# A change to a kernel

A Trainium2 kernel in raw Bass. Each change is traced through the code before it is run; then its result is given, and at the end why.

## The inputs

From the reference program:

~~~python
D_MODEL = 1024
BATCH = 1
SEQ = 512
DEPTH = 1
DEC_BATCH = 1
DEC_SEQ = 32
PAST_LEN = 1024
CHUNK = 64
LEFT_CHUNKS = 8
ATT_WINDOW = LEFT_CHUNKS * CHUNK
A_HEADS = 8
A_HEAD_DIM = 64
A_WIDTH = A_HEADS * A_HEAD_DIM
REL_CLIP = 128
R_HEADS = 4
R_KEY_DIM = 128
R_VAL_DIM = 128
R_WIDTH = R_HEADS * R_VAL_DIM
ROPE_BASE = 10000.0
D_FF = 4 * D_MODEL
NORM_EPS = 1e-6
GN_EPS = 1e-6
IN_SPLITS = (A_WIDTH, A_WIDTH, A_WIDTH, R_HEADS * R_KEY_DIM, R_HEADS * R_KEY_DIM, R_WIDTH, R_WIDTH, D_MODEL, D_MODEL)
IN_COLS = sum(IN_SPLITS)
IN_OFFSETS = tuple(int(o) for o in np.cumsum(IN_SPLITS)[:-1])
kernel_name = 'chunkband_relbias_attn_retention_hybrid_step'
_drawn_inputs = setup_inputs
def setup_inputs(seed: int = 0) -> dict:
    key = jax.random.key(seed)
    ks = jax.random.split(key, 18)
    def nrm(k, shape, scale):
        return scale * jax.random.normal(k, shape, jnp.float32)
    cache_len = min(ATT_WINDOW, PAST_LEN)
    return {
        'x_prompt': nrm(ks[0], (BATCH, SEQ, D_MODEL), 1.0),
        'x_sample': nrm(ks[1], (DEC_BATCH, DEC_SEQ, D_MODEL), 1.0),
        'cache_attn_k': nrm(ks[2], (DEPTH, DEC_BATCH, cache_len, A_HEADS, A_HEAD_DIM), 1.0),
        'cache_attn_v': nrm(ks[3], (DEPTH, DEC_BATCH, cache_len, A_HEADS, A_HEAD_DIM), 1.0),
        'state_retention': nrm(ks[4], (DEPTH, DEC_BATCH, R_HEADS, R_KEY_DIM, R_VAL_DIM), 1.0),
        'norm_mix_pre': 1.0 + nrm(ks[5], (DEPTH, D_MODEL), 0.05),
        'w_in': nrm(ks[6], (DEPTH, D_MODEL, IN_COLS), D_MODEL ** -0.5),
        'rel_bias_table': nrm(ks[7], (DEPTH, A_HEADS, 2 * REL_CLIP + 1), 0.5),
        'w_attn_out': nrm(ks[8], (DEPTH, A_WIDTH, D_MODEL), A_WIDTH ** -0.5),
        'w_ret_out': nrm(ks[9], (DEPTH, R_WIDTH, D_MODEL), R_WIDTH ** -0.5),
        'w_o': nrm(ks[10], (DEPTH, D_MODEL, D_MODEL), D_MODEL ** -0.5),
        'norm_mix_post': 1.0 + nrm(ks[11], (DEPTH, D_MODEL), 0.05),
        'norm_ffn_pre': 1.0 + nrm(ks[12], (DEPTH, D_MODEL), 0.05),
        'w_ff_up': nrm(ks[13], (DEPTH, D_MODEL, D_FF), D_MODEL ** -0.5),
        'w_ff_down': nrm(ks[14], (DEPTH, D_FF, D_MODEL), D_FF ** -0.5),
        'norm_ffn_post': 1.0 + nrm(ks[15], (DEPTH, D_MODEL), 0.05),
    }
def setup_inputs(seed=0):
    import zlib
    import numpy as np
    out = dict(_drawn_inputs(seed))
    spreads = {}
    factors = {}
    for name, (base, spread) in spreads.items():
        noise = np.random.default_rng([zlib.crc32(name.encode()), seed]).standard_normal(out[name].shape)
        drawn = base * np.exp(spread * noise) if base else spread * noise
        out[name] = jnp.asarray(drawn.astype(out[name].dtype))
    for name, factor in factors.items():
        out[name] = (out[name] * factor).astype(out[name].dtype)
    return out
~~~

## The kernel

This version passes the check below. Parts that the changes do not touch are left out, as marked.

~~~python
from contextlib import ExitStack
import concourse.bass as bass
import numpy as np
from concourse import mybir
D = 1024
P = 128
KT = D // P
SEQ, DEC = 512, 32
T = SEQ + DEC
HALF = T // 2
TILES = [(0, P), (P, P), (2 * P, P), (3 * P, P), (SEQ, DEC)]
AH, AD = 8, 64
PAIRS = AH // 2
CACHE = 512
RH, RD = 4, 128
# ... lines 16 to 18 left out
EPS = 1e-6
IN_COLS = 5632
D_FF = 4 * D
STAGE = 2 * P
RC = 136
NEG = -1.0e30
Z_AQ, Z_AK, Z_AV, Z_GATE, Z_SPARE, Z_RQ, Z_RK, Z_RV, Z_RG, Z_SLOTS = 0, 4, 8, 4, 12, 20, 24, 28, 32, 36
def shape_constants():
    f = np.float32
    ident = np.eye(P, dtype=f)
    flip = np.ascontiguousarray(ident[::-1])
# ... lines 30 to 35 left out
    rope = np.zeros((P, 2, T), f)
    rope[:half, 0] = rope[half:, 0] = cos
    rope[half:, 1] = -sin
    rope[:half, 1] = sin
    decay = np.zeros((P, RH, RC), f)
# ... lines 41 to 50 stand in the diff
class Order:
    def __init__(self, eng, sem):
        self.eng, self.sem, self.base, self.n = eng, sem, 0, 0
    def after(self, ins):
        ins.then_inc(self.sem, 1)
        self.n += 1
        self.eng.wait_ge(self.sem, self.base + self.n)
    def flatten(self):
        self.base, self.n = self.base + self.n, 0
    def body(self, i, per):
        self.start = self.base
        self.base, self.n, self.per = self.start + i * per, 0, per
    def leave(self, count):
        assert self.n == self.per, (self.n, self.per)
        self.base, self.n = self.start + count * self.per, 0
def build(nc, a, outs):
    fp, fr = mybir.dt.float32, mybir.dt.float32r
    ALU, ACT, AX = mybir.AluOpType, mybir.ActivationFunctionType, mybir.AxisListType
    ctx = ExitStack()
    with ctx:
        def sem(name):
            return ctx.enter_context(nc.semaphore(name))
# ... lines 73 to 76 left out
        def place(name, shape, dtype=fp, at=None):
            size = 4 * int(np.prod(shape[1:]))
            size += -size % 32
            where = top[0] if at is None else at
            if at is None:
                top[0] += size
                assert top[0] <= first + arena_bytes, (name, top[0] - first - arena_bytes)
            ends[name] = where + size
            return nc.alloc_sbuf_tensor_at(name, shape, dtype, offset=where)
        ends = {}
        xT = place("xT", [P, KT, T])
        act_hi = place("act_hi", [P, KT, T], fr)
        act_lo = place("act_lo", [P, KT, T], fr)
        w_raw = place("w_raw", [P, 2, KT, STAGE])
        w_hi = place("w_hi", [P, 2, KT, P], fr)
        w_lo = place("w_lo", [P, 2, KT, P], fr)
        rstd = place("rstd", [P, T])
        sqsum = place("sqsum", [P, T])
# ... lines 95 to 100 stand in the diff
        mid_hi = place("mid_hi", [P, KT, T], fr, at=z_at + 4 * T * Z_RQ)
        mid_lo = place("mid_lo", [P, KT, T], fr, at=z_at + 4 * T * (Z_RQ + KT))
        y_mix = place("y_mix", [P, KT, T], at=z_at + 4 * T * Z_GATE)
        y_ffn = place("y_ffn", [P, KT, T], at=z_at + 4 * T * (Z_GATE + KT))
        y_out = place("y_out", [P, 5, D], at=z_at + 4 * T * Z_RQ)
        x_nat = place("x_nat", [P, 5, D], at=z_at)
        hankel = place("hankel", [P, AH, 2 * P], at=z_at + 4 * T * Z_RQ)
# ... lines 108 to 116 stand in the diff
        v_cache = place("v_cache", [P, 4, P])
        q_pad = place("q_pad", [P, 2, T])
        k_pair = place("k_pair", [P, T])
# ... lines 120 to 124 left out
        att_nat = place("att_nat", [P, 5, P])
        neg_max = place("neg_max", [P, 8])
        row_sum = place("row_sum", [P, 8])
# ... lines 128 to 137 stand in the diff
        rope_a = place("rope_a", [P, T])
        rope_b = place("rope_b", [P, T])
        rk_nat = place("rk_nat", [P, 5, P])
# ... lines 141 to 156 left out
        relu = place("relu", [P, 2, T])
        relu2 = place("relu2", [P, 2, T])
        acc = [ctx.enter_context(nc.psum_tensor(f"acc{i}", [P, 2, 512], fp)) for i in range(2)]
# ... lines 160 to 174 stand in the diff
        scores_mm, max_ready, probs_ready = sem("scores_mm"), sem("max_ready"), sem("probs_ready")
# ... lines 176 to 182 stand in the diff
        ret_n_ready, ret_tr, retT_ready, state_out = sem("ret_n_ready"), sem("ret_tr"), sem("retT_ready"), sem("state_out")
        in_hi, in_lo, gates_ready, merge_ready, mid_hi_r, mid_lo_r = (
            sem("in_hi"), sem("in_lo"), sem("gates_ready"), sem("merge_ready"), sem("mid_hi_ready"), sem("mid_lo_ready"))
        sq_ready, sq_added = sem("sq_ready"), sem("sq_added")
        scaled_ready, x1_ready, h2_hi, h2_lo = sem("scaled_ready"), sem("x1_ready"), sem("h2_hi"), sem("h2_lo")
        relu2_ready, f_hi, f_lo = sem("relu2_ready"), sem("f_hi"), sem("f_lo")
# ... lines 189 to 195 stand in the diff
        def evacuated(eng, g, j):
            eng.wait_ge(acc_free, 4 * g + j + 3)
        w_in_v = a["w_in"].rearrange("(k p) n -> p k n", p=P)
# ... lines 199 to 209 left out
        def x_psum(t):
            n = TILES[t][1]
            if t in (0, 1):
                return acc[t][:].rearrange("p n (k c) -> p (n k) c", k=4)
            if t in (2, 3):
                return wk[:, 1024 * (t - 2):1024 * (t - 1)].rearrange("p (k c) -> p k c", k=KT)
            return acc[0][:, 0, 0:KT * n].rearrange("p (k c) -> p k c", k=KT)
# ... lines 217 to 219 left out
        def _(sp):
            for t, (s, n) in enumerate(TILES):
                src = a["x_prompt"][0, s:s + n, :] if t < 4 else a["x_sample"][0]
                sp.dma_start(x_nat[0:n, t, :], src).then_inc(x_in[t], 16)
            def load(buf, src_a, src_b, col):
                sp.dma_start(w_raw[:, buf, 0:4, :], src_a[:, :, bass.ds(col, STAGE)]).then_inc(w_in_sem[buf], 16)
                sp.dma_start(w_raw[:, buf, 4:8, :], src_b[:, :, bass.ds(col, STAGE)]).then_inc(w_in_sem[buf], 16)
            def load_body(g, src_a, src_b, col):
# ... lines 228 to 235 stand in the diff
                load_body(i + G_MERGE, w_ao_v, w_ro_v, 512 * i)
            with sp.Fori(0, 2) as i:
                load_body(i + G_WO, w_o_v[:, 0:4], w_o_v[:, 4:8], 512 * i)
# ... lines 239 to 244 left out
            for m in range(KT):
                sp.wait_ge(out_nat[m % 2], m // 2 + 1)
                cols = slice(P * m, P * m + P)
                sp.dma_start(outs["y_prompt"][0].rearrange("(t p) c -> p t c", p=P)[:, :, cols], y_out[:, 0:4, cols]).then_inc(y_stored, 16)
                sp.dma_start(outs["y_sample"][0][:, cols], y_out[0:DEC, 4, cols]).then_inc(y_stored, 16)
            sp.wait_ge(y_stored, 32 * KT)
        @block.gpsimd
# ... lines 252 to 262 stand in the diff
            pool.wait_ge(table_filled, 1)
# ... lines 264 to 285 stand in the diff
                    pool.wait_ge(sq_ready, k + 1)
                    ins = pool.tensor_tensor(sqsum[:], sqsum[:], sq[:, m % 2, :], ALU.add)
                    ins.then_inc(sq_added, 1)
                    pool.wait_ge(sq_added, k + 3)
# ... lines 290 to 296 stand in the diff
                pool.tensor_tensor(xT[:, m, :], xT[:, m, :], scaled[:, m % 2, :], ALU.add).then_inc(x1_ready, 1)
                pool.wait_ge(sq_ready, KT + m + 1)
                pool.tensor_tensor(sqsum[:], sqsum[:], sq[:, m % 2, :], ALU.add).then_inc(sq_added, 1)
                pool.wait_ge(sq_added, KT + m + 3)
            add_squares(3)
            for m in range(KT):
                pool.wait_ge(scaled_ready, KT + m + 1)
                pool.tensor_tensor(y_ffn[:, m, :], xT[:, m, :], scaled[:, m % 2, :], ALU.add).then_inc(outT_ready, 1)
        @block.scalar
        def _(act):
            order = Order(act, act_order)
            def split_hi(u, v, wait_load=None):
                if wait_load is not None:
                    act.wait_ge(w_in_sem[v // 2], wait_load)
                act.activation(w_hi[:, v % 2], w_raw[:, v // 2, :, P * (v % 2):P * (v % 2) + P], ACT.Copy).then_inc(hi_ready, 1)
            def split_ahead(g, j):
# ... lines 313 to 338 stand in the diff
            def exps(i, e):
                for k, t in enumerate(ORDER):
# ... lines 341 to 343 left out
                    act.activation(probs[0:n, P_COL[t]:P_COL[t] + WIDTH[t]], wk[0:n, S_COL[t]:S_COL[t] + WIDTH[t]],
                                   ACT.Exp, bias=neg_max[0:n, t:t + 1], accum_out=row_sum[0:n, t:t + 1]).then_inc(probs_ready, 1)
            def probsT_copy(i, e):
                act.wait_ge(pT_mm, 6 * i + 3 * e + 2)
                act.activation(probsT[:, 512:1024], wk[:, 512:1024], ACT.Copy).then_inc(pT_b, 1)
            def store_kv(i):
                for nat, ready, stored, name in ((k_nat, k_nat_ready, k_out, "new_k"), (v_nat, v_nat_ready, v_out, "new_v")):
# ... lines 351 to 353 left out
                    act.dma_start(outs[name + "_sample"][:, bass.ds(P * i, P)], nat[0:DEC, 4, :]).then_inc(stored, 16)
            with act.Fori(0, PAIRS) as i:
                g = i + G_RET
                act.wait_ge(attT_ready, i + 1)
# ... lines 358 to 361 left out
                act.wait_ge(v_out, 32 * i + 32)
                act.activation(v_nat[:, 0:4, :], wk[:, 1024:1536].rearrange("p (t c) -> p t c", t=4), ACT.Copy)
                act.activation(v_nat[0:DEC, 4, :], wk[0:DEC, 1536:1664], ACT.Copy).then_inc(v_nat_ready, 1)
# ... lines 365 to 367 left out
                probsT_copy(i, 0)
                split_ahead(g, 2)
# ... lines 370 to 380 stand in the diff
                split_ahead(g, 1)
                act.wait_ge(ret_a_ready, i + 1)
                act.dma_start(outs["new_state_prompt"][bass.ds(i, 1)].rearrange("h d e -> (h d) e"), states[:, 3, :]).then_inc(state_out, 16)
                act.dma_start(outs["new_state_sample"][bass.ds(i, 1)].rearrange("h d e -> (h d) e"), state_new[:]).then_inc(state_out, 16)
# ... lines 385 to 387 left out
                act.activation(gn_std[0:DEC, 4:5], gn_std[0:DEC, 4:5], ACT.Sqrt).then_inc(gn_root, 1)
                split_ahead(g, 3)
            act.wait_ge(mm_done, 4 * G_MERGE)
            for k in range(KT):
                if k == 4:
                    act.wait_ge(retT_ready, RH + 1)
                if k == 0:
                    act.wait_ge(attT_ready, PAIRS + 1)
                act.activation(act_hi[:, k, :], z[:, k if k < 4 else Z_RQ + k - 4, :], ACT.Copy).then_inc(in_hi, 1)
# ... lines 397 to 450 left out
        def _(pe):
            def column_tile(g, j, hi, lo, kt=range(KT), dst=None, first_=True, last=True, before=None):
                dst = acc[j % 2] if dst is None else dst
                if first_:
                    pe.wait_ge(lo_ready, 4 * g + j + 1)
                    pe.wait_ge(acc_free, 4 * g + j + 1)
                ks = list(kt)
                for k in ks:
                    if before:
                        before(k)
                    for n in range(2):
                        cols = slice(HALF * n, HALF * n + HALF)
                        pe.matmul(dst[:, n, 0:HALF], w_hi[:, j % 2, k, :], hi[:, k, cols], start=(k == ks[0]), stop=False)
                    for n in range(2):
                        cols = slice(HALF * n, HALF * n + HALF)
                        pe.matmul(dst[:, n, 0:HALF], w_hi[:, j % 2, k, :], lo[:, k, cols], start=False, stop=False)
                    for n in range(2):
                        cols = slice(HALF * n, HALF * n + HALF)
                        ins = pe.matmul(dst[:, n, 0:HALF], w_lo[:, j % 2, k, :], hi[:, k, cols], start=False, stop=(k == ks[-1]))
                if last:
                    ins.then_inc(mm_done, 1)
# ... lines 472 to 478 stand in the diff
                    pe.wait_ge(x_copied, 1)
                ps = x_psum(t)
                for k in range(KT):
                    ins = tr(ps[:, k, :], x_nat[0:n, t, P * k:P * k + P])
                ins.then_inc(x_tr, 1)
            pe.wait_ge(cache_k_in, 16)
            pe.wait_ge(x_copied, 4)
            for p in range(PAIRS):
# ... lines 487 to 511 stand in the diff
                    q = q_pad[:, e, s:s + n]
                    if t < 4:
# ... lines 514 to 548 left out
                return ins
            with pe.Fori(0, PAIRS) as i:
# ... lines 551 to 556 stand in the diff
                column_tile(g, 1, act_hi, act_lo)
                pe.wait_ge(k_nat_ready, i + 1)
# ... lines 559 to 570 left out
                ins.then_inc(att_tr, 1)
            with pe.Fori(0, RH) as i:
# ... lines 573 to 578 stand in the diff
                to_natural(rv, 1024).then_inc(rkv_tr, 1)
                column_tile(g, 1, act_hi, act_lo)
# ... lines 581 to 603 left out
            pe.wait_ge(retT_ready, RH + 1)
# ... lines 605 to 610 left out
            with pe.Fori(0, 2) as i:
                for j in range(4):
                    def merge_split(k):
                        pe.wait_ge(mid_lo_r, k + 1)
# ... lines 615 to 623 stand in the diff
                with pe.Fori(0, 2) as i:
                    for j in range(4):
                        column_tile(G_FFN + 4 * c + i, j, act_hi, act_lo, before=h2_split if j == 0 else None)
                def hidden_split(k):
                    pe.wait_ge(f_lo, 8 * c + k + 3)
# ... lines 629 to 631 left out
            with pe.Fori(0, 3) as c:
                ffn(c, False)
# ... lines 634 to 639 stand in the diff
                    pe.wait_ge(rstd_ready, 4)
                else:
# ... lines 642 to 646 left out
        def _(dve):
            order = Order(dve, dve_order)
            def copy(out, in_):
                return dve.tensor_scalar(out, in_, 1.0, None, ALU.mult)
            def split_lo(u, v):
                dve.wait_ge(hi_ready, u + 1)
                dve.tensor_tensor(w_lo[:, v % 2], w_raw[:, v // 2, :, P * (v % 2):P * (v % 2) + P],
                                  w_hi[:, v % 2].bitcast(fp), ALU.subtract).then_inc(lo_ready, 1)
            def split_ahead(g, j):
                split_lo(4 * g + j + 2, (j + 2) % 4)
            def to_z(g, j, slot):
# ... lines 658 to 688 stand in the diff
                for group, tiles in enumerate(((3,), (2, 0), (1, 4))):
                    for t in tiles:
# ... lines 691 to 694 left out
                        ins = dve.tensor_tensor(near, near, bias[0:n, bass.ds(h, 1), b:b + w].rearrange("p a c -> p (a c)"), ALU.add)
# ... lines 696 to 700 left out
            def probsT_copies(i, e):
# ... lines 702 to 705 left out
                dve.tensor_copy(probsT[0:DEC, 1408:1440], wk[0:DEC, 1408:1440]).then_inc(pT_c, 1)
# ... lines 707 to 715 left out
            with dve.Fori(0, PAIRS) as i:
                g = i + G_RET
                order.body(i, 8)
                for e in range(2):
                    rows = slice(AD * e, AD * e + AD)
# ... lines 721 to 773 stand in the diff
                                  head_c[:, 0:P].unsqueeze(1).to_broadcast([P, 4, P]), ALU.mult)
                dve.tensor_tensor(ret_a[0:DEC, SEQ:T], wk[0:DEC, SEQ:T], head_c[0:DEC, 0:DEC], ALU.mult)
                order.after(dve.tensor_copy(states[:, 0, :], wk[:, 1024:1024 + RD]))
                for t in range(1, 4):
                    order.after(dve.scalar_tensor_tensor(states[:, t, :], states[:, t - 1, :], head_c[:, P + 3:P + 4],
                                                         wk[:, 1024 + RD * t:1024 + RD * t + RD], ALU.mult, ALU.add))
# ... lines 780 to 786 stand in the diff
                    ins = dve.bn_stats(gn_stats[0:n, t, :], ret_o[0:n, t, :])
                order.after(ins)
# ... lines 789 to 793 left out
                dve.tensor_scalar(gn_std[0:DEC, 4:5], gn_mv[0:DEC, 4, 1:2], EPS, None, ALU.add).then_inc(gn_var, 1)
                dve.wait_ge(gn_root, i + 1)
                dve.reciprocal(gn_rstd[:, 0:4], gn_std[:, 0:4])
                order.after(dve.reciprocal(gn_rstd[0:DEC, 4:5], gn_std[0:DEC, 4:5]))
                for t, (s, n) in enumerate(TILES):
# ... lines 799 to 807 stand in the diff
            for k in range(KT):
                dve.wait_ge(in_hi, k + 1)
                dve.tensor_tensor(act_lo[:, k, :], z[:, k if k < 4 else Z_RQ + k - 4, :], act_hi[:, k, :].bitcast(fp), ALU.subtract)\
                    .then_inc(in_lo, 1)
# ... lines 812 to 818 stand in the diff
                                      z[:, bass.ds(Z_GATE + m, 1), :].rearrange("p a (n c) -> p (a n) c", n=2), ALU.mult)
                    ins = dve.tensor_tensor(halves(part_b[:]), wk_halves[j % 2][:, :, 0:HALF],
                                            z[:, bass.ds(Z_GATE + KT + m, 1), :].rearrange("p a (n c) -> p (a n) c", n=2), ALU.mult)
# ... lines 822 to 836 stand in the diff
                dve.scalar_tensor_tensor(act_lo[:, m, :], xT[:, m, :], gains[:, 2, m:m + 1], act_hi[:, m, :].bitcast(fp),
                                         ALU.mult, ALU.subtract).then_inc(h2_lo, 1)
# ... lines 839 to 846 left out
            norm(2)
            def up(c, i):
# ... lines 849 to 867 stand in the diff
                    up(c, i)
                with dve.Fori(0, 2) as i:
# ... lines 870 to 876 left out
            def natural(m):
                dve.wait_ge(out_tr, m + 1)
                dve.tensor_copy(y_out[:, 0:4, P * m:P * m + P], out_psum(m)[:, 0:SEQ].rearrange("p (t c) -> p t c", t=4))
                dve.tensor_copy(y_out[0:DEC, 4, P * m:P * m + P], out_psum(m)[0:DEC, SEQ:5 * P]).then_inc(out_nat[0], 1)
# ... lines 881 to 918 left out
~~~

## The check

Each version is built for the chip and then run in the instruction-level simulator with its race detector on. The run must end, and the outputs must be finite and agree with the reference within bounds. A version can fail by a data race, a semaphore race, a deadlock, NaN or inf, wrong values, a read of memory that it has not written, or a refusal by the build. The simulator fills memory that was never written with NaN and refuses most reads of bytes that still belong to an earlier tile. The race detector takes semaphore waits and drains, with what follows from them, as order. Queue order serves between TensorE's matmuls and transposes, except in the row-tile case below; on another engine it does not order a compute instruction's write after an earlier compute instruction's read, whatever the distance. It also counts as data races, when nothing orders them, two engines on one PSUM bank and 32-partition quadrant, reads included; two matmuls from different row tiles of one tiling mode into one bank and quadrant; and two Pool instructions in which different Q7 cores both read or both write the same 16 partitions, the cores being counted from each operand's start partition. A wait on an engine's compute instruction covers its earlier compute instructions. Most reads of SBUF or PSUM bytes last written under another tensor's name are refused, padding included.

## Change 1, to the kernel above

~~~diff
--- before.py
+++ after.py
@@ -41,10 +41,11 @@
     t = np.arange(P)
     for h in range(RH):
         lg = np.log1p(-np.exp2(-5.0 - h))
-        decay[:, h, :P] = np.where(t[None, :] >= t[:, None], np.exp(-(t[:, None] + 1.0) * lg), 0.0)
+        key = RD ** -0.5
+        decay[:, h, :P] = np.where(t[None, :] >= t[:, None], key * np.exp(-(t[:, None] + 1.0) * lg), 0.0)
         decay[:, h, P] = np.exp((t + 1.0) * lg)
-        decay[:, h, P + 1] = np.exp((P - 1.0 - t) * lg)
-        decay[:DEC, h, P + 2] = np.exp((DEC - 1.0 - t[:DEC]) * lg)
+        decay[:, h, P + 1] = key * np.exp((P - 1.0 - t) * lg)
+        decay[:DEC, h, P + 2] = key * np.exp((DEC - 1.0 - t[:DEC]) * lg)
         decay[:, h, P + 3] = np.exp(P * lg)
         decay[:, h, P + 4] = np.exp(DEC * lg)
     return {"ident": ident, "flip": flip, "ones": np.ones((P, P), f), "rope": rope, "decay": decay}
@@ -95,6 +96,11 @@
         ident = place("ident_sb", [P, P])
         ones = place("ones_sb", [P, P])
         gains = place("gains_sb", [P, 4, KT])
+        tok_var = place("tok_var", [P, 8])
+        tok_rstd = place("tok_rstd", [P, 8])
+        rope = place("rope_sb", [P, 2, T])
+        decay = place("decay_sb", [P, RH, RC])
+        state_in = place("state_in", [P, RH, RD])
         z_at = top[0]
         z = place("z", [P, Z_SLOTS, T])
         work_at = top[0]
@@ -108,9 +114,9 @@
         k_cache = place("k_cache", [P, 4, AH * AD], at=ends["hankel"])
         table_row = place("table_row", [AH, 3 * P], at=ends["k_cache"])
         flip = place("flip_sb", [P, P], at=ends["table_row"])
-        xg = place("xg", [P, KT, P], at=ends["flip_sb"])
-        xsq = place("xsq", [P, KT, P], at=ends["xg"])
-        assert ends["x_nat"] <= z_at + 4 * T * Z_SPARE and ends["xsq"] <= work_at
+        xg = place("xg", [P, 2, KT, P], at=ends["flip_sb"])
+        x_waste = place("x_waste", [P, 2, D], at=ends["xg"])
+        assert ends["x_nat"] <= z_at + 4 * T * Z_SPARE and ends["x_waste"] <= work_at
         bias = place("bias", [P, AH, 2 * P], at=z_at + 4 * T * Z_SPARE)
         kcT = place("kcT", [P, PAIRS, CACHE], at=ends["bias"])
         assert ends["kcT"] <= z_at + 4 * T * Z_RQ
@@ -128,10 +134,8 @@
         row_inv = place("row_inv", [P, 8])
         att_end = top[0]
         top[0] = work_at
-        rope = place("rope_sb", [P, 2, T])
-        decay = place("decay_sb", [P, RH, RC])
         head_c = place("head_c", [P, RC])
-        state_in = place("state_in", [P, RH, RD])
+        gate_sig = place("gate_sig", [P, T])
         rq = place("rq", [P, T])
         rk = place("rk", [P, T])
         rv = place("rv", [P, T])
@@ -160,15 +164,16 @@
         wk = ctx.enter_context(nc.psum_tensor("wk", [P, 2048], fp))
         wk_halves = [wk[:, 1024 * i:1024 * i + 1024].rearrange("p (n c) -> p n c", n=2) for i in range(2)]
         table_ext = nc.dram_tensor("table_ext", (AH, 3 * P), fp, kind="Internal").ap()
-        const_in = sem("const_in")
+        ident_in, const_in = sem("ident_in"), sem("const_in")
         x_in = [sem(f"x_in{t}") for t in range(5)]
         w_in_sem = [sem("w_loaded0"), sem("w_loaded1")]
         cache_k_in, table_in, table_filled, table_out, hankel_in = (
             sem("cache_k_in"), sem("table_in"), sem("table_filled"), sem("table_out"), sem("hankel_in"))
-        x_tr, x_copied, xg_ready, x_hi, x_lo, x_sq, x_sum = (
-            sem("x_tr"), sem("x_copied"), sem("xg_ready"), sem("x_hi"), sem("x_lo"), sem("x_sq"), sem("x_sum"))
+        x_tr, x_copied, xg_ready, x_hi, x_lo, x_sum_act, x_sum_dve, var_clear = (
+            sem("x_tr"), sem("x_copied"), sem("xg_ready"), sem("x_hi"), sem("x_lo"), sem("x_sum_act"), sem("x_sum_dve"), sem("var_clear"))
         kc_tr, kc_ready, bias_mm, bias_ready = sem("kc_tr"), sem("kc_ready"), sem("bias_mm"), sem("bias_ready")
-        sum_mm, var_ready, std_ready, rstd_ready = sem("sum_mm"), sem("var_ready"), sem("std_ready"), sem("rstd_ready")
+        sum_mm, var_ready, std_ready, tok_rstd_ready, spread_mm, rstd_ready = (
+            sem("sum_mm"), sem("var_ready"), sem("std_ready"), sem("tok_rstd_ready"), sem("spread_mm"), sem("rstd_ready"))
         hi_ready, lo_ready, mm_done, acc_free = sem("hi_ready"), sem("lo_ready"), sem("mm_done"), sem("acc_free")
         dve_order, act_order, pool_order = sem("dve_order"), sem("act_order"), sem("pool_order")
         pair_ready, kv_tr, k_nat_ready, v_nat_ready = sem("pair_ready"), sem("kv_tr"), sem("k_nat_ready"), sem("v_nat_ready")
@@ -176,7 +181,7 @@
         pT_mm, pT_a, pT_b, pT_c = sem("pT_mm"), sem("pT_a"), sem("pT_b"), sem("pT_c")
         pv_mm, att_nat_ready, att_tr, attT_ready = sem("pv_mm"), sem("att_nat_ready"), sem("att_tr"), sem("attT_ready")
         k_out, v_out, v_cache_in = sem("k_out"), sem("v_out"), sem("v_cache_in")
-        ret_const_in, gate_sig = sem("ret_const_in"), sem("gate_sig")
+        ret_const_in, gate_sig_ready, swish_ready, rotated = sem("ret_const_in"), sem("gate_sig_ready"), sem("swish_ready"), sem("rotated")
         ret_ready, rkv_tr, rk_nat_ready, rv_nat_ready = sem("ret_ready"), sem("rkv_tr"), sem("rk_nat_ready"), sem("rv_nat_ready")
         ret_s_mm, ret_a_ready, ret_o_mm, gn_var, gn_root = (
             sem("ret_s_mm"), sem("ret_a_ready"), sem("ret_o_mm"), sem("gn_var"), sem("gn_root"))
@@ -189,7 +194,7 @@
         outT_ready, out_tr, y_stored, y_zero = sem("outT_ready"), sem("out_tr"), sem("y_stored"), sem("y_zero")
         out_nat = [sem("out_nat_even"), sem("out_nat_odd")]
         block = ctx.enter_context(nc.Block())
-        CREDITS = {k_out: 32, v_out: 32, state_out: 32, attT_ready: 1, retT_ready: 1, sq_added: 2, f_lo: 2, acc_free: 2}
+        CREDITS = {k_out: 32, v_out: 32, state_out: 32, attT_ready: 1, retT_ready: 1, ret_o_mm: 1, swish_ready: 1, sq_added: 2, f_lo: 2, acc_free: 2}
         G_RET, G_GATE, G_MERGE, G_WO, G_FFN = 3, 7, 11, 13, 15
         def halves(ap):
             return ap.rearrange("p (n c) -> p n c", n=2)
@@ -228,8 +233,12 @@
                 for buf in range(2):
                     sp.wait_ge(lo_ready, 4 * g - 2 + 2 * buf)
                     load(buf, src_a, src_b, col + STAGE * buf)
-            for buf in range(2):
-                load(buf, w_in_v[:, 0:4], w_in_v[:, 4:8], STAGE * buf)
+            load(0, w_in_v[:, 0:4], w_in_v[:, 4:8], 0)
+            sp.dma_start(k_cache[:], a["cache_attn_k"].rearrange("(t p) c -> p t c", p=P)).then_inc(cache_k_in, 16)
+            load(1, w_in_v[:, 0:4], w_in_v[:, 4:8], STAGE)
+            sp.dma_start(rope[:], a["rope"]).then_inc(ret_const_in, 16)
+            sp.dma_start(decay[:], a["decay"]).then_inc(ret_const_in, 16)
+            sp.dma_start(state_in[:], a["state_retention"].rearrange("h d e -> d h e")).then_inc(ret_const_in, 16)
             with sp.Fori(1, G_MERGE) as g:
                 load_body(g, w_in_v[:, 0:4], w_in_v[:, 4:8], 512 * g)
             with sp.Fori(0, 2) as i:
@@ -252,11 +261,6 @@
         def _(pool):
             order = Order(pool, pool_order)
             pool.dma_start(table_row[:, 0:TABLE], a["rel_bias_table"]).then_inc(table_in, 16)
-            pool.dma_start(ident[:], a["ident"]).then_inc(const_in, 16)
-            pool.dma_start(ones[:], a["ones"]).then_inc(const_in, 16)
-            pool.dma_start(flip[:], a["flip"]).then_inc(const_in, 16)
-            pool.dma_start(gains[:], a["gains"]).then_inc(const_in, 16)
-            pool.dma_start(k_cache[:], a["cache_attn_k"].rearrange("(t p) c -> p t c", p=P)).then_inc(cache_k_in, 16)
             pool.wait_ge(table_in, 16)
             pool.tensor_copy(table_row[:, TABLE:3 * P],
                              table_row[:, TABLE - 1:TABLE].to_broadcast([AH, 3 * P - TABLE])).then_inc(table_filled, 1)
@@ -264,22 +268,34 @@
             pool.dma_start(table_ext, table_row[:]).then_inc(table_out, 16)
             pool.wait_ge(table_out, 16)
             pool.dma_start(hankel[:], bass.AP(table_ext.tensor, 1, [[1, P], [3 * P, AH], [1, 2 * P]])).then_inc(hankel_in, 16)
-            pool.wait_ge(const_in, 64)
-            for t, (s, n) in enumerate(TILES):
-                pool.wait_ge(x_copied, t + 1)
-                if t:
-                    pool.wait_ge(x_lo, t)
-                pool.tensor_tensor(xg[:, :, 0:n], xT[:, :, s:s + n],
-                                   gains[:, 0, :].unsqueeze(2).to_broadcast([P, KT, n]), ALU.mult).then_inc(xg_ready, 1)
+            pool.wait_ge(ret_const_in, 48)
+            pool.wait_ge(acc_free, 2 + 4 * G_GATE)
             pool.wait_ge(attT_ready, PAIRS + 1)
             pool.wait_ge(k_out, 32 * PAIRS + 32)
             pool.wait_ge(v_out, 32 * PAIRS + 32)
-            pool.dma_start(rope[:], a["rope"]).then_inc(ret_const_in, 16)
-            pool.dma_start(decay[:], a["decay"]).then_inc(ret_const_in, 16)
-            pool.dma_start(state_in[:], a["state_retention"].rearrange("h d e -> d h e")).then_inc(ret_const_in, 16)
+            def row(slot):
+                return z[:, bass.ds(slot, 1), :].rearrange("p a c -> p (a c)")
+            def rotary(out, slot):
+                order.after(pool.tensor_tensor(rope_a[:], row(slot), rope[:, 0, :], ALU.mult))
+                for to, frm in ((0, RD // 2), (RD // 2, 0)):
+                    ins = pool.tensor_tensor(rope_b[to:to + RD // 2, :],
+                                             z[frm:frm + RD // 2, bass.ds(slot, 1), :].rearrange("p a c -> p (a c)"),
+                                             rope[frm:frm + RD // 2, 1, :], ALU.mult)
+                    order.after(ins)
+                return pool.tensor_tensor(out[:], rope_a[:], rope_b[:], ALU.add)
+            with pool.Fori(0, RH) as i:
+                order.body(i, 7)
+                pool.wait_ge(ret_o_mm, i + 1)
+                order.after(rotary(rq, Z_RQ + i))
+                rotary(rk, Z_RK + i).then_inc(rotated, 1)
+                pool.wait_ge(rotated, i + 1)
+                pool.wait_ge(gate_sig_ready, i + 1)
+                pool.tensor_tensor(row(Z_RG + i), row(Z_RG + i), gate_sig[:], ALU.mult).then_inc(swish_ready, 1)
+            order.leave(RH)
             pool.wait_ge(state_out, 32 * RH + 32)
             def add_squares(norm):
-                pool.wait_ge(sum_mm, norm)
+                if norm > 1:
+                    pool.wait_ge(sum_mm, norm - 1)
                 order.after(pool.memset(sqsum[:], 0.0))
                 for m in range(KT):
                     k = KT * (norm - 1) + m
@@ -290,7 +306,7 @@
             pool.wait_ge(mid_lo_r, KT)
             pool.memset(y_ffn[:], 0.0).then_inc(y_zero, 1)
             add_squares(1)
-            pool.wait_ge(sum_mm, 2)
+            pool.wait_ge(sum_mm, 1)
             order.after(pool.memset(sqsum[:], 0.0))
             for m in range(KT):
                 pool.wait_ge(scaled_ready, m + 1)
@@ -313,26 +329,31 @@
                 act.wait_ge(mm_done, 4 * g + j + 1)
                 v = (j + 2) % 4
                 split_hi(4 * g + j + 2, v, {0: 32 * (g + 1), 2: 32 * (g + 2)}.get(j))
+            act.dma_start(ident[:], a["ident"]).then_inc(ident_in, 16)
+            act.dma_start(gains[:], a["gains"]).then_inc(const_in, 16)
+            act.dma_start(ones[:], a["ones"]).then_inc(const_in, 16)
+            act.dma_start(flip[:], a["flip"]).then_inc(const_in, 16)
             for counter, n in CREDITS.items():
                 act.sem_inc(counter, n)
             for t, (s, n) in enumerate(TILES):
+                if t == 0:
+                    act.wait_ge(var_clear, 1)
+                if t < 2:
+                    act.wait_ge(x_in[t], 16)
+                    act.activation(x_waste[0:n, 0, :], x_nat[0:n, t, :], ACT.Square, accum_out=tok_var[0:n, t:t + 1]).then_inc(x_sum_act, 1)
                 act.wait_ge(x_tr, t + 1)
-                ins = act.activation(xT[:, :, s:s + n], x_psum(t), ACT.Copy)
-                ins.then_inc(x_copied, 1)
-                act.wait_ge(x_copied, t + 1)
-                if t:
-                    act.wait_ge(x_sum, t)
-                act.activation(xsq[:, :, 0:n], xT[:, :, s:s + n], ACT.Square).then_inc(x_sq, 1)
+                act.activation(xT[:, :, s:s + n], x_psum(t), ACT.Copy).then_inc(x_copied, 1)
                 act.wait_ge(xg_ready, t + 1)
-                act.activation(act_hi[:, :, s:s + n], xg[:, :, 0:n], ACT.Copy).then_inc(x_hi, 1)
-            split_hi(0, 0, 32)
+                act.activation(act_hi[:, :, s:s + n], xg[:, t % 2, :, 0:n], ACT.Copy).then_inc(x_hi, 1)
+                if t == 3:
+                    split_hi(0, 0, 32)
             split_hi(1, 1)
+            def root(norm):
+                act.wait_ge(var_ready, norm + 1)
+                act.activation(tok_rstd[:, 0:5], tok_var[:, 0:5], ACT.Sqrt).then_inc(std_ready, 1)
+            root(0)
             act.wait_ge(kc_tr, 1)
             act.activation(kcT[:], wk[:].rearrange("p (a b) -> p a b", a=PAIRS), ACT.Copy).then_inc(kc_ready, 1)
-            def root(norm):
-                act.wait_ge(var_ready, norm + 1)
-                act.activation(rstd[:], rstd[:], ACT.Sqrt).then_inc(std_ready, 1)
-            root(0)
             with act.Fori(0, G_RET) as g:
                 for j in range(4):
                     split_ahead(g, j)
@@ -370,11 +391,15 @@
                 exps(i, 1)
                 probsT_copy(i, 1)
                 split_ahead(g, 3)
-            act.wait_ge(acc_free, 2 + 4 * G_GATE)
-            act.activation(z[:, Z_SPARE:Z_SPARE + 4, :], z[:, Z_RG:Z_RG + 4, :], ACT.Sigmoid).then_inc(gate_sig, 1)
+            act.wait_ge(attT_ready, PAIRS + 1)
+            act.wait_ge(k_out, 32 * PAIRS + 32)
+            act.wait_ge(v_out, 32 * PAIRS + 32)
             with act.Fori(0, RH) as i:
                 g = i + G_GATE
+                act.wait_ge(swish_ready, i + 1)
                 split_ahead(g, 0)
+                act.activation(gate_sig[:], z[:, bass.ds(Z_RG + i, 1), :].rearrange("p a c -> p (a c)"), ACT.Sigmoid)\
+                    .then_inc(gate_sig_ready, 1)
                 act.wait_ge(rkv_tr, i + 1)
                 act.activation(rv_nat[:, 0:4, :], wk[:, 1024:1536].rearrange("p (t c) -> p t c", t=4), ACT.Copy)
                 act.activation(rv_nat[0:DEC, 4, :], wk[0:DEC, 1536:1664], ACT.Copy).then_inc(rv_nat_ready, 1)
@@ -472,7 +497,7 @@
             def tr(out, in_):
                 n = in_.shape[0]
                 return pe.transpose(out, in_, ident[0:n, 0:n])
-            pe.wait_ge(const_in, 64)
+            pe.wait_ge(ident_in, 16)
             for t, (s, n) in enumerate(TILES):
                 pe.wait_ge(x_in[t], 16)
                 if t == 4:
@@ -487,25 +512,30 @@
                 for t in range(4):
                     ins = tr(wk[:, 512 * p + P * t:512 * p + P * t + P], k_cache[:, t, P * p:P * p + P])
             ins.then_inc(kc_tr, 1)
+            def feature_sum(norm):
+                for t, (s, n) in enumerate(TILES):
+                    ins = pe.matmul(wk[0:n, 1024 + t:1025 + t], sqsum[:, s:s + n], ones[:, 0:1], start=True, stop=True)
+                ins.then_inc(sum_mm, 1)
+            def spread(norm):
+                pe.wait_ge(tok_rstd_ready, norm + 1)
+                for t, (s, n) in enumerate(TILES):
+                    ins = pe.matmul(wk[:, s:s + n], tok_rstd[0:n, t:t + 1].to_broadcast([n, P]), ident[0:n, 0:n], start=True, stop=True)
+                ins.then_inc(spread_mm, 1)
+            pe.wait_ge(kc_ready, 1)
+            spread(0)
+            pe.wait_ge(x_copied, 5)
+            pe.wait_ge(x_lo, 5)
+            with pe.Fori(0, G_RET) as g:
+                for j in range(4):
+                    column_tile(g, j, act_hi, act_lo)
             pe.wait_ge(hankel_in, 16)
-            pe.wait_ge(kc_ready, 1)
+            pe.wait_ge(const_in, 48)
+            pe.wait_ge(rstd_ready, 1)
             for h in range(AH):
                 for b in range(2):
                     ins = pe.matmul(wk[:, 256 * h + P * b:256 * h + P * b + P], hankel[:, h, P * (1 - b):P * (1 - b) + P], flip[:],
                                     start=True, stop=True)
             ins.then_inc(bias_mm, 1)
-            def feature_sum(norm):
-                for n in range(2):
-                    ins = pe.matmul(wk_halves[0][:, n, 0:HALF], ones[:], sqsum[:, HALF * n:HALF * n + HALF], start=True, stop=True)
-                ins.then_inc(sum_mm, 1)
-            pe.wait_ge(bias_ready, 1)
-            pe.wait_ge(x_sum, 5)
-            feature_sum(0)
-            pe.wait_ge(x_copied, 5)
-            pe.wait_ge(x_lo, 5)
-            with pe.Fori(0, G_RET) as g:
-                for j in range(4):
-                    column_tile(g, j, act_hi, act_lo)
             def scores(i, e):
                 for t in ORDER:
                     s, n = TILES[t]
@@ -551,6 +581,7 @@
                 g = i + G_RET
                 column_tile(g, 0, act_hi, act_lo)
                 pe.wait_ge(pair_ready, i + 1)
+                pe.wait_ge(bias_ready, 1)
                 pe.wait_ge(attT_ready, i + 1)
                 to_natural(k_pair, 0)
                 to_natural(v_pair, 1024).then_inc(kv_tr, 1)
@@ -573,6 +604,7 @@
                 g = i + G_GATE
                 column_tile(g, 0, act_hi, act_lo)
                 pe.wait_ge(ret_ready, i + 1)
+                pe.wait_ge(rotated, i + 1)
                 pe.wait_ge(retT_ready, i + 1)
                 pe.wait_ge(attT_ready, PAIRS + 1)
                 to_natural(rk, 0)
@@ -615,9 +647,10 @@
                     column_tile(i + G_WO, j, mid_hi, mid_lo, before=merge_split if j == 0 else None)
             pe.wait_ge(sq_added, KT + 2)
             feature_sum(1)
+            spread(1)
             pe.wait_ge(sq_added, 2 * KT + 2)
-            pe.wait_ge(rstd_ready, 2)
             feature_sum(2)
+            spread(2)
             def ffn(c, last):
                 def h2_split(k):
                     pe.wait_ge(h2_lo, k + 1)
@@ -634,6 +667,7 @@
             ffn(3, True)
             pe.wait_ge(sq_added, 3 * KT + 2)
             feature_sum(3)
+            spread(3)
             for m in range(KT):
                 pe.wait_ge(outT_ready, m + 1)
                 if m < 2:
@@ -658,31 +692,49 @@
                 dve.wait_ge(mm_done, 4 * g + j + 1)
                 dve.tensor_tensor(z[:, bass.ds(slot, 1), :].rearrange("p a (n c) -> p (a n) c", n=2),
                                   acc[j % 2][:, :, 0:HALF], halves(rstd[:]), ALU.mult).then_inc(acc_free, 1)
+            dve.memset(tok_var[:], 1.0).then_inc(var_clear, 1)
+            dve.memset(q_pad[:], 0.0)
+            dve.wait_ge(const_in, 48)
+            dve.wait_ge(var_clear, 1)
             for t, (s, n) in enumerate(TILES):
-                dve.wait_ge(x_sq, t + 1)
-                dve.tensor_reduce(sqsum[:, s:s + n], xsq[:, :, 0:n].rearrange("p k c -> p c k"), AX.X, ALU.add).then_inc(x_sum, 1)
+                if t >= 2:
+                    dve.wait_ge(x_in[t], 16)
+                    dve.scalar_tensor_tensor(x_waste[0:n, 1, :], x_nat[0:n, t, :], 1.0, x_nat[0:n, t, :], ALU.mult, ALU.mult,
+                                             accum_out=tok_var[0:n, t:t + 1]).then_inc(x_sum_dve, 1)
+                dve.wait_ge(x_copied, t + 1)
+                dve.tensor_tensor(xg[:, t % 2, :, 0:n], xT[:, :, s:s + n],
+                                  gains[:, 0, :].unsqueeze(2).to_broadcast([P, KT, n]), ALU.mult).then_inc(xg_ready, 1)
                 dve.wait_ge(x_hi, t + 1)
-                dve.tensor_tensor(act_lo[:, :, s:s + n], xg[:, :, 0:n], act_hi[:, :, s:s + n].bitcast(fp), ALU.subtract)\
+                dve.tensor_tensor(act_lo[:, :, s:s + n], xg[:, t % 2, :, 0:n], act_hi[:, :, s:s + n].bitcast(fp), ALU.subtract)\
                     .then_inc(x_lo, 1)
-            split_lo(0, 0)
+                if t == 3:
+                    split_lo(0, 0)
             split_lo(1, 1)
-            dve.memset(q_pad[:], 0.0)
+            def norm(n):
+                if n:
+                    dve.wait_ge(sum_mm, n)
+                    dve.tensor_scalar(tok_var[:, 0:4], wk[:, 1024:1028], 1.0 / D, EPS, ALU.mult, ALU.add)
+                    dve.tensor_scalar(tok_var[0:DEC, 4:5], wk[0:DEC, 1028:1029], 1.0 / D, EPS, ALU.mult, ALU.add).then_inc(var_ready, 1)
+                else:
+                    dve.wait_ge(x_sum_act, 2)
+                    dve.wait_ge(x_sum_dve, 3)
+                    dve.tensor_scalar(tok_var[:, 0:5], tok_var[:, 0:5], 1.0 / D, EPS, ALU.mult, ALU.add).then_inc(var_ready, 1)
+                dve.wait_ge(std_ready, n + 1)
+                dve.reciprocal(tok_rstd[:, 0:5], tok_rstd[:, 0:5]).then_inc(tok_rstd_ready, 1)
+                dve.wait_ge(spread_mm, n + 1)
+                dve.tensor_copy(rstd[:], wk[:, 0:T]).then_inc(rstd_ready, 1)
+                dve.wait_ge(rstd_ready, n + 1)
+            norm(0)
+            order.flatten()
+            with dve.Fori(0, G_RET) as g:
+                for j in range(4):
+                    to_z(g, j, 4 * g + j)
+                    split_ahead(g, j)
             dve.wait_ge(bias_mm, 1)
             order.after(dve.tensor_tensor(bias[:], wk[:].rearrange("p (h c) -> p h c", h=AH),
                                           hankel[:, :, 2 * P - 1:2 * P].to_broadcast([P, AH, 2 * P]), ALU.subtract))
             dve.memset(bias[0:AD, :, P + AD:2 * P], NEG).then_inc(bias_ready, 1)
-            def norm(n):
-                dve.wait_ge(sum_mm, n + 1)
-                dve.tensor_scalar(halves(rstd[:]), wk_halves[0][:, :, 0:HALF], 1.0 / D, EPS, ALU.mult, ALU.add).then_inc(var_ready, 1)
-                dve.wait_ge(std_ready, n + 1)
-                dve.reciprocal(rstd[:], rstd[:]).then_inc(rstd_ready, 1)
-                dve.wait_ge(rstd_ready, n + 1)
-            norm(0)
             order.flatten()
-            with dve.Fori(0, G_RET) as g:
-                for j in range(4):
-                    split_ahead(g, j)
-                    to_z(g, j, 4 * g + j)
             def masked_max(i, e):
                 h = 2 * i + e
                 dve.wait_ge(scores_mm, h + 1)
@@ -721,53 +773,39 @@
                     dve.tensor_scalar(q_pad[rows, e, :], z[rows, bass.ds(i, 1), :].rearrange("p a c -> p (a c)"), AD ** -0.5, None, ALU.mult)
                 copy(k_pair[:], z[:, bass.ds(Z_AK + i, 1), :].rearrange("p a c -> p (a c)"))
                 copy(v_pair[:], z[:, bass.ds(Z_AV + i, 1), :].rearrange("p a c -> p (a c)")).then_inc(pair_ready, 1)
+                to_z(g, 0, Z_RQ + 4 * i)
                 split_ahead(g, 0)
-                to_z(g, 0, Z_RQ + 4 * i)
                 dve.wait_ge(kv_tr, i + 1)
                 dve.wait_ge(k_out, 32 * i + 32)
                 dve.tensor_copy(k_nat[:, 0:4, :], wk[:, 0:512].rearrange("p (t c) -> p t c", t=4))
                 dve.tensor_copy(k_nat[0:DEC, 4, :], wk[0:DEC, 512:640]).then_inc(k_nat_ready, 1)
+                to_z(g, 1, Z_RQ + 4 * i + 1)
                 split_ahead(g, 1)
-                to_z(g, 1, Z_RQ + 4 * i + 1)
                 masked_max(i, 0)
                 probsT_copies(i, 0)
                 att_to_natural(i, 0)
+                to_z(g, 2, Z_RQ + 4 * i + 2)
                 split_ahead(g, 2)
-                to_z(g, 2, Z_RQ + 4 * i + 2)
                 masked_max(i, 1)
                 probsT_copies(i, 1)
                 att_to_natural(i, 1)
                 dve.wait_ge(att_tr, i + 1)
                 copy(z[:, bass.ds(i, 1), :].rearrange("p a c -> p (a c)"), wk[:, 0:T]).then_inc(attT_ready, 1)
+                to_z(g, 3, Z_RQ + 4 * i + 3)
                 split_ahead(g, 3)
-                to_z(g, 3, Z_RQ + 4 * i + 3)
             order.leave(PAIRS)
-            dve.wait_ge(gate_sig, 1)
-            order.after(dve.tensor_tensor(z[:, Z_RG:Z_RG + 4, :], z[:, Z_RG:Z_RG + 4, :], z[:, Z_SPARE:Z_SPARE + 4, :], ALU.mult))
-            dve.wait_ge(ret_const_in, 48)
-            order.flatten()
-            def rotary(out, slot, scale):
-                src = z[:, bass.ds(slot, 1), :].rearrange("p a c -> p (a c)")
-                dve.scalar_tensor_tensor(rope_a[:], src, scale, rope[:, 0, :], ALU.mult, ALU.mult)
-                for to, frm in ((0, 64), (64, 0)):
-                    ins = dve.scalar_tensor_tensor(rope_b[to:to + 64, :], z[frm:frm + 64, bass.ds(slot, 1), :].rearrange("p a c -> p (a c)"),
-                                                   scale, rope[frm:frm + 64, 1, :], ALU.mult, ALU.mult)
-                order.after(ins)
-                order.after(dve.tensor_tensor(out[:], rope_a[:], rope_b[:], ALU.add))
             with dve.Fori(0, RH) as i:
                 g = i + G_GATE
-                order.body(i, 12)
+                order.body(i, 8)
                 copy(head_c[:], decay[:, bass.ds(i, 1), :].rearrange("p a c -> p (a c)"))
-                rotary(rq, Z_RQ + i, 1.0)
-                rotary(rk, Z_RK + i, float(np.float32(RD ** -0.5)))
                 copy(rv[:], z[:, bass.ds(Z_RV + i, 1), :].rearrange("p a c -> p (a c)")).then_inc(ret_ready, 1)
+                to_z(g, 0, Z_GATE + 4 * i)
                 split_ahead(g, 0)
-                to_z(g, 0, Z_GATE + 4 * i)
                 dve.wait_ge(rkv_tr, i + 1)
                 dve.tensor_scalar(rk_nat[:, 0:4, :], wk[:, 0:512].rearrange("p (t c) -> p t c", t=4), head_c[:, P + 1:P + 2], None, ALU.mult)
                 dve.tensor_scalar(rk_nat[0:DEC, 4, :], wk[0:DEC, 512:640], head_c[0:DEC, P + 2:P + 3], None, ALU.mult).then_inc(rk_nat_ready, 1)
+                to_z(g, 1, Z_GATE + 4 * i + 1)
                 split_ahead(g, 1)
-                to_z(g, 1, Z_GATE + 4 * i + 1)
                 dve.wait_ge(ret_s_mm, i + 1)
                 dve.wait_ge(state_out, 32 * i + 32)
                 dve.tensor_tensor(ret_a[:, 0:SEQ].rearrange("p (t c) -> p t c", t=4), wk[:, 0:SEQ].rearrange("p (t c) -> p t c", t=4),
@@ -780,7 +818,7 @@
                 dve.scalar_tensor_tensor(state_new[:], state_in[:, bass.ds(i, 1), :].rearrange("p a c -> p (a c)"), head_c[:, P + 4:P + 5],
                                          wk[:, 1536:1536 + RD], ALU.mult, ALU.add).then_inc(ret_a_ready, 1)
                 to_z(g, 2, Z_GATE + 4 * i + 2)
-                dve.wait_ge(ret_o_mm, i + 1)
+                dve.wait_ge(ret_o_mm, i + 2)
                 dve.tensor_scalar(ret_o[:, 0:4, :], wk[:, 0:SEQ].rearrange("p (t c) -> p t c", t=4), head_c[:, P:P + 1], None, ALU.mult)
                 order.after(dve.tensor_scalar(ret_o[0:DEC, 4, :], wk[0:DEC, SEQ:SEQ + RD], head_c[0:DEC, P:P + 1], None, ALU.mult))
                 for t, (s, n) in enumerate(TILES):
@@ -799,9 +837,10 @@
                     ins = dve.tensor_scalar(ret_n[0:n, t, :], ret_o[0:n, t, :], gn_mv[0:n, t, 0:1], gn_rstd[0:n, t:t + 1],
                                             ALU.subtract, ALU.mult)
                 ins.then_inc(ret_n_ready, 1)
+                to_z(g, 3, Z_GATE + 4 * i + 3)
                 split_ahead(g, 3)
-                to_z(g, 3, Z_GATE + 4 * i + 3)
                 dve.wait_ge(ret_tr, i + 1)
+                dve.wait_ge(swish_ready, i + 2)
                 dve.tensor_tensor(z[:, bass.ds(Z_RQ + i, 1), :].rearrange("p a c -> p (a c)"), wk[:, 1024:1024 + T],
                                   z[:, bass.ds(Z_RG + i, 1), :].rearrange("p a c -> p (a c)"), ALU.mult).then_inc(retT_ready, 1)
             order.leave(RH)
@@ -812,7 +851,6 @@
             with dve.Fori(0, 2) as i:
                 for j in range(4):
                     m = 4 * i + j
-                    split_ahead(i + G_MERGE, j)
                     dve.wait_ge(gates_ready, m + 1)
                     dve.wait_ge(mm_done, 4 * G_MERGE + m + 1)
                     dve.tensor_tensor(halves(part_a[:]), acc[j % 2][:, :, 0:HALF],
@@ -822,15 +860,16 @@
                     ins.then_inc(acc_free, 1)
                     evacuated(dve, i + G_MERGE, j)
                     dve.tensor_tensor(merged[:, j % 2, :], part_a[:], part_b[:], ALU.add).then_inc(merge_ready, 1)
+                    split_ahead(i + G_MERGE, j)
                     dve.wait_ge(mid_hi_r, m + 1)
                     dve.tensor_tensor(mid_lo[:, bass.ds(m, 1), :].rearrange("p a c -> p (a c)"), merged[:, j % 2, :],
                                       mid_hi[:, bass.ds(m, 1), :].rearrange("p a c -> p (a c)").bitcast(fp), ALU.subtract).then_inc(mid_lo_r, 1)
             with dve.Fori(0, 2) as i:
                 for j in range(4):
-                    split_ahead(i + G_WO, j)
                     dve.wait_ge(mm_done, 4 * (i + G_WO) + j + 1)
                     copy(y_mix[:, bass.ds(4 * i + j, 1), :].rearrange("p a (n c) -> p (a n) c", n=2),
                                     acc[j % 2][:, :, 0:HALF]).then_inc(acc_free, 1)
+                    split_ahead(i + G_WO, j)
             norm(1)
             def h2_low(m):
                 dve.wait_ge(h2_hi, m + 1)
@@ -849,19 +888,19 @@
                 for j in range(4):
                     g = G_FFN + 4 * c + i
                     k = 8 * c + 4 * i + j
-                    split_ahead(g, j)
                     dve.wait_ge(mm_done, 4 * g + j + 1)
                     dve.scalar_tensor_tensor(halves(relu[:, j % 2, :]), acc[j % 2][:, :, 0:HALF], 0.0, halves(rstd[:]),
                                              ALU.max, ALU.mult).then_inc(acc_free, 1)
+                    split_ahead(g, j)
                     dve.wait_ge(f_hi, k + 1)
                     dve.tensor_tensor(mid_lo[:, bass.ds(4 * i + j, 1), :].rearrange("p a c -> p (a c)"), relu2[:, j % 2, :],
                                       mid_hi[:, bass.ds(4 * i + j, 1), :].rearrange("p a c -> p (a c)").bitcast(fp), ALU.subtract).then_inc(f_lo, 1)
             def down_tile(g, j, m, ahead=True):
-                if ahead:
-                    split_ahead(g, j)
                 dve.wait_ge(mm_done, 4 * g + j + 1)
                 y = y_ffn[:, bass.ds(m, 1), :].rearrange("p a (n c) -> p (a n) c", n=2)
                 dve.tensor_tensor(y, y, acc[j % 2][:, :, 0:HALF], ALU.add).then_inc(acc_free, 1)
+                if ahead:
+                    split_ahead(g, j)
             dve.wait_ge(y_zero, 1)
             with dve.Fori(0, 3) as c:
                 with dve.Fori(0, 2) as i:
~~~

### Trace

1. The diff in order.
- `decay`: the factor `RD ** -0.5` moves into columns 0..P-1, P+1 and P+2.
- New resident `tok_var`, `tok_rstd`; `rope`, `decay`, `state_in` move ahead of `z`; `xg` doubles, `x_waste` replaces `xsq`; `gate_sig` becomes a work tile.
- Semaphores: `ident_in`, `x_sum_act`, `x_sum_dve`, `var_clear`, `tok_rstd_ready`, `spread_mm`, `gate_sig_ready`, `swish_ready`, `rotated`. Credits of 1 on `ret_o_mm` and `swish_ready`.
- SP loads `k_cache`, `rope`, `decay`, `state_in` early; ACT loads the constants.
- Pool takes the rotary and the gate product; DVE takes the `xg` product.
- Norm: sums per token, root on [P,5], spread by PE into `wk` banks 0 and 1.
- PE: the bias matmuls follow the first three groups. DVE: `to_z` precedes `split_ahead`; `order.body(i, 8)`.

2. Space inside `z`. A slot is 544*4 = 2176 bytes, so 36 slots are 78336. From slot 20: 43520 + 8192 `hankel` + 8192 `k_cache` + 1536 `table_row` + 512 `flip` + 8192 `xg` + 8192 `x_waste` = 78336. `ends["x_waste"] <= work_at` holds with equality. The resident growth is 64 + 4352 + 2176 + 2048 = 8640 bytes. The work-region tiles and `arena_bytes` are partly left out, so no total is formed.

3. Are the overlays still safe with bias formed after G_RET? The first loop writes slots `4 * g + j`, 0 to 11. That covers `x_nat` (20480 bytes), but stays below `bias` at slot 12 and `hankel` at slot 20. `x_nat` readers are finished: PE waits `x_lo` 5, and `norm(0)` waits `x_sum_act` 2 and `x_sum_dve` 3. Slot 20 is first written after DVE waits `bias_mm` and reads `hankel` itself, with `order.after`. This closes.

4. The x phase. `xg[:, t % 2]` at t=2 overwrites what DVE read for `act_lo` at t=0. DVE has then waited `x_hi` 2; ACT raised it after `xg_ready` 2, a DVE instruction later than that read. The earlier read is covered. `tok_var` is cleared before ACT's accumulator by `act.wait_ge(var_clear, 1)`. ACT's two writes of `x_waste[.,0]` are separated by `xg_ready` 1, and DVE's three writes of half 1 by `x_hi`. `split_hi(0, 0, 32)` at t=3 follows `xg_ready` 4, and `split_lo` follows `hi_ready` 1, so there is no cycle.

5. The norm. `feature_sum` writes five columns of bank 2 with `start=True`. Each is a complete single matmul, so clearing bits loses no partial sum under the Trainium skill's PSUM page. `spread(0)` follows `kc_ready`, which ends ACT's read of `wk`; the bias matmuls wait `rstd_ready` 1, which ends DVE's read. Rows 32..127 of column 4 start from the memset value, so the root is finite. `add_squares(1)` drops its wait, and no PE read of `sqsum` precedes it now.

6. Swapped `to_z` and `split_ahead`. `to_z(g, j)` needs `mm_done` 4g+j+1, whose tile needs `lo_ready` 4g+j+1. For g=0, j=0 that is split 0, done in the x phase. For g=0, j=2 it is split 2, done after `to_z(0, 0)`. `acc_free` starts at 2. No wait points forward.

7. The Pool loop. Three `order.after` calls in each rotary plus one around the first give 7, matching `order.body(i, 7)`. DVE loses two in each of two rotaries, 12 - 4 = 8. Trip 0 passes `ret_o_mm` 1 by credit; trip 1 needs 2, PE's first; trip 3 needs 4. DVE's `ret_o_mm, i + 2` is shifted to suit. `swish_ready` runs ACT i+1, DVE i+2, so trip 0 has DVE wait for 2, after Pool's first product. The order sigmoid, product, retT has no cycle.

8. Does ACT's sigmoid read a Z_RG slot too early, its `acc_free` wait being gone? Trip 0 reads slot 32, evacuation number 25. `split_ahead(7, 0)` waits `mm_done` 29, whose tile waited `acc_free` 29, meaning 27 evacuations. Slot 35 is evacuation 28 and is read at trip 3. Pool waits `acc_free` 30. This closes.

9. Who now waits for the `decay` load? The removed lines include `dve.wait_ge(ret_const_in, 48)`. The writer is `sp.dma_start(decay[:], a["decay"]).then_inc(ret_const_in, 16)`. The first reader is DVE at trip 0: `copy(head_c[:], decay[:, bass.ds(i, 1), :]...)`. The one printed wait left on `ret_const_in` is Pool's.

10. Can Pool's wait reach DVE indirectly? What Pool raises after it first is `rotated`, then `swish_ready`. PE waits `rotated` after `ret_ready`, which DVE raises two instructions after the `head_c` copy. DVE waits `swish_ready` at the end of the trip. Both are too late for trip 0. They do cover `state_in` on DVE, read after `ret_s_mm`; Pool's own `rope` reads follow its own wait on `ret_const_in`.

11. Could a left-out line carry the wait? Before the change these loads were issued only after Pool saw `attT_ready` at PAIRS+1. An unchanged wait on `ret_const_in` ahead of the last attT increment, on any engine that the increment needs, would have stopped the passing version. The lines between that increment and the `head_c` copy are printed for DVE, and hold `to_z(g, 3, ...)`, `split_ahead(g, 3)` and `order.leave`. Their waits lead to PE and ACT work on weight tiles, not to Pool.

12. Does a later SP load give the order? DVE does follow `hi_ready`, hence ACT's waits on `w_in_sem`, whose later loads were issued behind `decay` on the same queue. The Trainium skill's DMA page says completion is not FIFO per issuing engine, and that each dependent access must wait on that DMA's own semaphore. The check counts semaphore waits and what follows from them. Loads issued in sequence on SP do not by themselves complete in sequence, so DMA write and DVE read have no order between them. Trips 1 to 3 are covered by trip 0's `swish_ready` and `ret_s_mm`.

13. Remaining places. The Pool operands all lie in SBUF. The half-swap instructions of the rotary are separated by waits, so cores starting at partition 0 and 64 do not meet unordered. The key factor appears once on every key path: column block, P+1 and P+2. The summation by `accum_out` on DVE's `scalar_tensor_tensor` is a smaller uncertainty, which the Trainium skill does not settle.

14. The forecast is a data race on `decay`, between the SP load and DVE's first `head_c` copy. It does not depend on timing, though the load would in practice land long before, and the values would be right. The doubt is whether the detector treats one queue's DMAs as finishing in order; if so, the version passes.

Verdict before the run: it fails with a data race (chance of passing: 30 in 100).

### Result

The version passed the check.

## Why change 1 passed

A near version failed with a data race:

~~~text
RaceCondition: Single-core race (core 0)
WRITE(gate_sig_93) without proper synchronization with prior op READ(gate_sig_93) which is Pool instruction #18, but this WRITE is only synchronized with Pool instructions through #17.
Prior Instruction I-437 :  PL TensorTensor out=[dt.float32@z_65_set:R[Pool_tmp_444][[19584, 128], [1, 544]]] in=[dt.float32@z_65_set:R[Pool_tmp_444][[19584, 128], [1, 544]], dt.float32@gate_sig_93_set:[[544, 128], [1, 544]]] op=AluOpType.mult  update:S[swish_ready]++1
[cut]
~~~

From that version to this one:

~~~diff
--- before.py
+++ after.py
@@ -195,5 +195,5 @@
         out_nat = [sem("out_nat_even"), sem("out_nat_odd")]
         block = ctx.enter_context(nc.Block())
-        CREDITS = {k_out: 32, v_out: 32, state_out: 32, attT_ready: 1, retT_ready: 1, ret_o_mm: 1, sq_added: 2, f_lo: 2, acc_free: 2}
+        CREDITS = {k_out: 32, v_out: 32, state_out: 32, attT_ready: 1, retT_ready: 1, ret_o_mm: 1, swish_ready: 1, sq_added: 2, f_lo: 2, acc_free: 2}
         G_RET, G_GATE, G_MERGE, G_WO, G_FFN = 3, 7, 11, 13, 15
         def halves(ap):
@@ -397,7 +397,8 @@
             with act.Fori(0, RH) as i:
                 g = i + G_GATE
+                act.wait_ge(swish_ready, i + 1)
+                split_ahead(g, 0)
                 act.activation(gate_sig[:], z[:, bass.ds(Z_RG + i, 1), :].rearrange("p a c -> p (a c)"), ACT.Sigmoid)\
                     .then_inc(gate_sig_ready, 1)
-                split_ahead(g, 0)
                 act.wait_ge(rkv_tr, i + 1)
                 act.activation(rv_nat[:, 0:4, :], wk[:, 1024:1536].rearrange("p (t c) -> p t c", t=4), ACT.Copy)
@@ -840,5 +841,5 @@
                 split_ahead(g, 3)
                 dve.wait_ge(ret_tr, i + 1)
-                dve.wait_ge(swish_ready, i + 1)
+                dve.wait_ge(swish_ready, i + 2)
                 dve.tensor_tensor(z[:, bass.ds(Z_RQ + i, 1), :].rearrange("p a c -> p (a c)"), wk[:, 1024:1024 + T],
                                   z[:, bass.ds(Z_RG + i, 1), :].rearrange("p a c -> p (a c)"), ALU.mult).then_inc(retT_ready, 1)
~~~

The closest spot is the single buffer `gate_sig`. ACT writes it each trip, `act.activation(gate_sig[:], ...)`, and Pool reads it in the product that raises `swish_ready`. The line that keeps it right is `act.wait_ge(swish_ready, i + 1)`. With the credit `swish_ready: 1`, trip 0 passes at once; trip 1 needs 2, Pool's first product; trip 3 needs 4, the third. DVE's `swish_ready, i + 2` allows for the credit.

The near version had neither credit nor ACT wait. Its message names the pair: the new write of `gate_sig` against Pool instruction #18, the product, with order only through #17. That #17 is likely the instruction raising `rotated`, which PE awaits before `rkv_tr`, which ACT awaits. The rule, that a write needs a wait covering the earlier read, comes from the check and the message.

The `decay` read that the trace blamed is ordered too, likely through the full counts of the later weight loads on the same queue. SP issues later weight loads behind `decay`; ACT waits on `w_in_sem`; DVE waits on `hi_ready`, all before the first `head_c` copy.

The trace in hindsight. Step 12 went wrong. It traced the path from `decay` through the later SP loads, `w_in_sem` and `hi_ready`, then dropped it with "completion is not FIFO per issuing engine".

The skill page's warning concerns a later DMA on fewer engines. The same passage says a semaphore increment lands only after every earlier write from that SDMA engine. `decay` and the weight loads both span 128 partitions, so by that page's rule each uses 16 engines, and the full later counts then cover `decay`. On a chip this is not run.

Step 12 also overreads the page's advice, which is about a DMA that reads what another wrote. Step 10 miscounts: `ret_ready` is raised by the instruction next after the `head_c` copy, not two after. Step 7 counted `swish_ready` only for a cycle and never asked what protects `gate_sig` from being overwritten.

To carry over. When a change drops a direct wait on a DMA, follow later DMAs of the same issuer through their semaphores, and compare how many SDMA engines each uses. When a one-slot buffer gains a reader on another engine, find the wait that holds back its next write.
